# A change to a kernel

A Trainium2 kernel in raw Bass for eight cores. Each change is traced through the code before it is run; then its result is given, and at the end why.

## The inputs

From the reference program:

~~~python
D_MODEL = 2048
BATCH = 8
SEQ = 2048
DEPTH = 2
N_META = 16
MLSTM_W = D_MODEL // 2
CONV_W = D_MODEL - MLSTM_W
MLSTM_HEADS = 4
DV = MLSTM_W // MLSTM_HEADS
DQK = DV // 2
QK_W = MLSTM_HEADS * DQK
CHUNK = 64
CONV_K = 3
D_FF = -(-8 * D_MODEL // (3 * 256)) * 256
GATE_CAP = 15.0
EPS = 1e-6
SPLIT_SIZES = (QK_W, QK_W, MLSTM_W, MLSTM_W, MLSTM_HEADS, MLSTM_HEADS, CONV_W, CONV_W, CONV_W)
D_IN = sum(SPLIT_SIZES)
kernel_name = "hymba_mlstm_shortconv_swiglu"
def setup_inputs(seed: int = 0) -> dict:
    key = jax.random.key(seed)
    ks = jax.random.split(key, 14)
    nrm = lambda k, shape, s: jax.random.normal(k, shape, jnp.float32) * s
    gain = lambda k, shape: 1.0 + 0.02 * jax.random.normal(k, shape, jnp.float32)
    b_i = nrm(ks[4], (DEPTH, MLSTM_HEADS), 0.1)
    b_f = 3.0 + nrm(ks[5], (DEPTH, MLSTM_HEADS), 0.5)
    return {
        "x": nrm(ks[0], (BATCH, SEQ, D_MODEL), 1.0),
        "meta_tokens": nrm(ks[1], (N_META, D_MODEL), 1.0),
        "norm_mix_w": gain(ks[2], (DEPTH, D_MODEL)),
        "w_in": nrm(ks[3], (DEPTH, D_MODEL, D_IN), D_MODEL ** -0.5),
        "b_gates": jnp.concatenate([b_i, b_f], axis=-1),
        "conv_w": nrm(ks[6], (DEPTH, CONV_K, CONV_W), CONV_K ** -0.5),
        "mlstm_norm_w": gain(ks[7], (DEPTH, MLSTM_W)),
        "w_out": nrm(ks[8], (DEPTH, D_MODEL, D_MODEL), D_MODEL ** -0.5),
        "norm_ffn_w": gain(ks[9], (DEPTH, D_MODEL)),
        "w_gate": nrm(ks[10], (DEPTH, D_MODEL, D_FF), D_MODEL ** -0.5),
        "w_up": nrm(ks[11], (DEPTH, D_MODEL, D_FF), D_MODEL ** -0.5),
        "w_down": nrm(ks[12], (DEPTH, D_FF, D_MODEL), D_FF ** -0.5),
        "norm_final_w": gain(ks[13], (D_MODEL,)),
    }
~~~

## The kernel

This version passes the check below. Parts that the changes do not touch are left out, as marked.

~~~python
from contextlib import ExitStack
import numpy as np
import concourse.bass as bass
import concourse.mybir as mybir
from concourse.bass_utils import run_bass_kernel_spmd
F32 = mybir.dt.float32
BF16 = mybir.dt.bfloat16
F16 = mybir.dt.float16
AF = mybir.ActivationFunctionType
ALU = mybir.AluOpType
D = 2048
KC = 16
NH = 4
DQK = 128
DV = 256
DFF = 5632
NX = 1024
NM = 16
T = NX + NM
EPS = 1e-6
GATE_CAP = 15.0
C_NMW, C_NFW, C_NFIN, C_MNW, C_CVW, C_BG, NCOLS = 0, 32, 64, 80, 96, 144, 160
FF_BLOCKS = [(0, 11), (11, 11), (22, 11), (33, 11)]
GROUPS = [[(0, 260), (260, 260), (520, 260), (780, 260)], [(0, 512), (512, 512)]]
X_GROUPS = [(NM, 512), (NM + 512, 512)]
WAVES = [
    [("L", 0), ("L", 1), ("L", 2), ("L", 3), ("V", 0), ("L", 4), ("V", 1), ("L", 5), ("V", 2), ("L", 6), ("V", 3),
     ("Q", 0), ("L", 7), ("V", 4), ("Q", 1), ("L", 8), ("V", 5), ("R", 8), ("V", 6), ("Q", 2), ("V", 7), ("V", 8), ("Q", 3)],
    [("X", 2), ("X", 3), ("L", 0), ("L", 1), ("V", 0), ("L", 2), ("V", 1), ("L", 3), ("V", 2), ("S", 4), ("V", 3),
     ("L", 4), ("Q0", 0), ("S", 5), ("L", 5), ("Q1", 0), ("S", 6), ("L", 6), ("V", 4), ("S", 7), ("L", 7), ("V", 5),
     ("R", 7), ("V", 6), ("V", 7), ("Q", 1)],
]
CHUNKS = [[(0, NM)] + [(NM + 128 * i, 128) for i in range(8)], [(128 * i, 128) for i in range(8)]]
NSLOT = 4
PLANS = [
    [("v", 0), ("v", 1), ("qk", 0), ("qk", 1), ("og", 0), ("conv", 0), ("og", 1), ("qk", 2), ("v", 2), ("og", 2),
     ("conv", 1), ("qk", 3), ("v", 3), ("og", 3), ("conv", 2), ("conv", 3)],
    [("v", 0), ("qk", 0), ("og", 0), ("v", 1), ("qk", 1), ("conv", 0), ("og", 1), ("qk", 2), ("v", 2), ("og", 2),
     ("qk", 3), ("v", 3), ("og", 3), ("conv", 1), ("conv", 2), ("conv", 3)],
]
SLOT_COLS = 256
# ... lines 42 to 44 left out
    def __init__(self, bank, before, full, after):
        self.bank, self.before, self.full, self.after = bank, before, full, after
class Engine:
    def __init__(self, e):
        self.e = e
        self.past = {}
    def wait_ge(self, sem, value):
        if value > self.past.get(id(sem), 0):
            self.past[id(sem)] = value
            self.e.wait_ge(sem, value)
class Plan:
    def __init__(self):
        self.items = []
        self.full = [0] * 8
        self.empty = [0] * 8
        self.tally = dict.fromkeys(
            ("x", "rcol", "hb", "row", "sq", "acc", "silu", "mx", "fin", "og", "hm", "qtil", "cbf", "step", "tmpm", "ebc",
             "hmn", "nsq", "ep2", "cst", "num", "dc", "bka", "gates", "sqrow", "ones", "chain", "norm", "sums", "comb", "plain"), 0)
        self.ring, self.turn = list(range(8)), 0
        self.last = None
    def add(self, kind, **kw):
        kw["kind"] = kind
        self.items.append(kw)
        return kw
    def n(self, what, by=1):
        self.tally[what] += by
        return self.tally[what]
    def take(self, readers=1, fulls=1, bank=None):
        if bank is None:
            bank = self.ring[self.turn % len(self.ring)]
            self.turn += 1
        before = self.empty[bank]
        self.full[bank] += fulls
        self.empty[bank] += readers
        self.last = Use(bank, before, self.full[bank], self.empty[bank])
        return self.last
def heads_layout():
    q0, k0, v0, o0, g0, u0, b0, c0 = 0, 512, 1024, 2048, 3072, 3080, 4104, 5128
    def cols_of(base, i, w):
        return np.arange(base + i * w, base + (i + 1) * w)
    def qk(h):
        return np.concatenate([cols_of(q0, h, 128), cols_of(k0, h, 128)])
    def v(h):
        return cols_of(v0, h, 256)
    def og(h):
        return cols_of(o0, h, 256)
    def conv(p):
        a, b = 2 * p, 2 * p + 1
        return [np.concatenate([cols_of(u0, a, 128), cols_of(c0, a, 128)]),
                np.concatenate([cols_of(b0, a, 128), cols_of(u0, b, 128)]),
                np.concatenate([cols_of(c0, b, 128), cols_of(b0, b, 128)])]
# ... lines 96 to 98 left out
    for kind, i in PLANS[0]:
# ... lines 100 to 108 left out
    for hf in range(2):
# ... lines 110 to 118 left out
ALLK = list(range(KC))
MIXK = list(range(8, KC)) + list(range(8))
def make_plan():
    p = Plan()
    cur = {"hf": 0, "groups": GROUPS[0], "chunks": CHUNKS[0]}
# ... lines 124 to 126 left out
    norm_of, comb_used, sums_of, comb_of = {}, {}, {}, {}
    hb_of, mxn_of, fin_of, acc_of = {}, {}, {}, {}
    ready = {}
    def over(t0, n):
        return [g for g, (a, m) in enumerate(cur["groups"]) if t0 < a + m and a < t0 + n]
    def tiles_over(t0, n):
        return [c for c, (a, m) in enumerate(cur["chunks"]) if t0 < a + m and a < t0 + n]
    def after(n, fn):
        state["later"].append([n, fn])
    def run_later(every=False):
        due = []
        for item in state["later"]:
            item[0] -= 1
            if item[0] <= 0 or every:
                due.append(item)
        state["later"] = [i for i in state["later"] if i not in due]
        for item in due:
            item[1]()
    ring_w = {"order": [0, 1, 2, 3], "turn": 0, "uses": [0] * 4, "held": [None] * 4, "src": iter(weight_stream())}
    def weights():
        b = ring_w["order"][ring_w["turn"] % len(ring_w["order"])]
        ring_w["turn"] += 1
        ring_w["uses"][b] += 1
        slot = {"buf": b, "load": ring_w["uses"][b], "src": next(ring_w["src"]), "last": None}
        p.add("W", slot=slot, old=ring_w["held"][b])
        ring_w["held"][b] = slot
        return slot
    def turn_weights(four):
        seq = [ring_w["order"][(ring_w["turn"] + i) % len(ring_w["order"])] for i in range(len(ring_w["order"]))]
        ring_w.update(order=seq + [3] if four else [b for b in seq if b != 3], turn=0)
    def step_ready():
        nch, s = len(cur["chunks"]), at["s"]
        if state["steps"] is None:
            return False
        t0, n = cur["chunks"][(s - 2) % nch]
        ok_c = s < 2 or at["og"] >= len(cur["groups"]) * ((s - 2) // nch) + over(t0, n)[-1]
        ok_b = not 1 <= s <= NH * nch or at["v"] >= (s - 1) // nch
        ok_a = s >= NH * nch or at["qk"] >= s // nch
        return ok_a and ok_b and ok_c
    def run_step():
        if next(state["steps"], None) is None:
            state["steps"] = None
        at["s"] += 1
    def steps_until(what, h):
        while at[what] < h:
            assert step_ready()
            run_step()
            state["credit"] -= 1.0
    def tick(weight=1.0):
        run_later()
        if state["steps"] is not None:
            state["credit"] = min(state["credit"] + state["rate"] * weight, 3.0)
            while state["credit"] >= 1.0 and step_ready():
                state["credit"] -= 1.0
                run_step()
    def source(t0, n):
        if cur["from_x"]:
            return {"tile": tile_of[tiles_over(t0, n)[-1]], "hbn": None}
        return {"tile": None, "hbn": [hb_of[k, over(t0, n)[-1]] for k in range(KC)]}
    def row_src(g):
        return row_of[g] if not cur["rows"] else cur["rows"][tiles_over(*cur["groups"][g])[-1]]
    def v_unit(h, slot, c, l):
        steps_until("B", h - 2)
        if c == len(cur["chunks"]) - 1:
            at["v"] = h
        t0, n = cur["chunks"][c]
        u = p.take(readers=2 if h == 0 else 1)
        slot["last"] = u
        ready["v", h] = u
        p.add("V", h=h, c=c, l=l, t0=t0, n=n, u=u, slot=slot, rcol=rcol_of[c], **source(t0, n))
        if h == 0:
            ready["graw"] = u
        tick(0.75)
    def unit(kind, slot, off, g, src="hb", **kw):
        t0, tn = cur["groups"][g]
        u = p.take()
        slot["last"] = u
        where = source(t0, tn) if src == "hb" else {}
        return p.add(kind, slot=slot, off=off, g=g, t0=t0, tn=tn, u=u, **where, **kw)
    def qk_units(h, slot, g):
        steps_until("A", h - 2)
        if g == len(cur["groups"]) - 1:
            at["qk"] = h
        for s in range(2):
            it = unit("QK", slot, 128 * s, g, h=h, s=s, row=row_src(g))
            ready["qk", h, g] = it["u"]
            tick()
    def og_slot(h):
        slot = weights()
# ... lines 216 to 226 left out
    def conv_pair(l, hf, q):
        ws = [weights()]
        for cc in range(2):
            c = 2 * q + cc
            ws.append(weights())
            where = [(0, 0), (0, 128), (1, 0)] if cc == 0 else [(1, 128), (2, 0), (2, 128)]
            for g in range(len(cur["groups"])):
                for i, (s, o) in enumerate(where):
                    it = unit("CONV", ws[s], o, g, c=c, i=i, l=l, hf=hf, row=row_src(g), og=p.tally["og"], sqr=p.tally["sqrow"],
                              final=g == len(cur["groups"]) - 1, before=cur["groups"][g - 1][1] if g else 0)
                    ready["conv", g] = it["u"]
                    tick()
    def gates_chain():
        p.add("GCHAIN", u=ready["graw"], q=p.n("chain"))
    def gates_sum():
        ready["gates"] = p.n("gates")
        p.add("GSUM", u=p.take(), chunks=cur["chunks"], q=p.tally["chain"])
    def mlstm_steps(l, hf):
# ... lines 245 to 250 left out
        for s in range(ns + 2):
            A = B = C = None
            if s < ns:
# ... lines 254 to 257 left out
                A = dict(h=h, c=c, t0=t0, n=n, par=h % 2, first=hf == 0 and c == 0, qk=ready["qk", h, over(t0, n)[-1]],
                         gates=ready["gates"])
            if 0 <= s - 1 < ns:
# ... lines 261 to 269 left out
                B = dict(h=h, c=c, n=n, par=h % 2, first=hf == 0 and c == 0, v=ready["v", h], nxt=nxt, ones=p.tally["ones"])
            if 0 <= s - 2 < ns:
                h, c = todo[s - 2]
                t0, n = chunks[c]
                C = dict(h=h, c=c, t0=t0, n=n, og=ready["og", h, over(t0, n)[-1]])
# ... lines 275 to 289 left out
    def square_rows():
        for g, (t0, tn) in enumerate(cur["groups"]):
            p.add("SQROW", t0=t0, tn=tn, row=row_src(g), sqr=p.n("sqrow"))
    def load(c, kind, j, nxt):
        t0, n = cur["chunks"][c]
        us = [p.take(2) for _ in range(4)]
        rcol_of[c] = p.n("rcol")
        tile_of[c] = us[3]
        p.add("LOAD", c=c, t0=t0, n=n, us=us, rcol=rcol_of[c], stage=(kind, j), x=ready["x", c], seen=ready.get(("seen", c)), half=cur["hf"])
        if c > 0:
            rows(c - 1)
        ready["stage", kind, j] = us[3], rcol_of[c]
        if nxt is not None:
            fetch_x(cur["hf"], nxt, kind, j)
    def rows(c):
        t0, n = cur["chunks"][c]
        u = p.take()
        cur["rows"][c] = u
        p.add("ROW", c=c, t0=t0, n=n, u=u, rcol=rcol_of[c])
    def fetch_x(hf, c, kind, j, old=None):
        key = (kind, j)
        p.tally[key] = p.tally.get(key, 0) + 1
        ready["x", c] = p.tally[key]
        p.add("X", hf=hf, c=c, stage=(kind, j), old=ready.get(("stage", kind, j)), pe=old, hm=p.tally["hm"])
    def store(i, hf, key, j, st, groups):
        c = i + (1 if hf == 0 else 0)
        t0, n = CHUNKS[hf][c]
        us = [p.take() for _ in range(4)]
        k = ("out", key, j)
        old = p.tally.get(k, 0)
        p.tally[k] = old + 1
        g = [g for g, (a, m) in enumerate(X_GROUPS if hf == 0 else GROUPS[1]) if t0 < a + m and a < t0 + n][-1]
        p.add("STORE", i=i, hf=hf, c=c, t0=t0, us=us, key=key, j=j, st=st, old=old, rcol=ready["rcol_out", hf, c],
              fin=ready["fin", hf, g])
        ready["seen", c] = us[2]
    def heads_phase(l, hf, loader):
        chunks, groups = cur["chunks"], cur["groups"]
# ... lines 327 to 370 left out
        def qk_slot(h):
            w = weights()
            for g in range(len(groups)):
                qk_units(h, w, g)
        def v_slot(h):
            w = weights()
            for c in range(len(chunks)):
                v_unit(h, w, c, l)
        do = {"qk": qk_slot, "v": v_slot, "og": og_slot, "conv": lambda i: conv_pair(l, hf, i)}
        for kind, i in PLANS[l][4 if loader is not None else 2:]:
            do[kind](i)
        while state["steps"] is not None:
            run_step()
        state["credit"] = 0.0
    def norm_row(g):
        t0, tn = cur["groups"][g]
        row_of[g] = ("row", p.n("row"))
        p.add("NROW", g=g, t0=t0, tn=tn, u=p.take(), acc=acc_of[g])
    def norm_col(g, out=None):
        cs = [c for c, (t0, n) in enumerate(cur["chunks"]) if over(t0, n) and over(t0, n)[-1] == g]
        parts = [[c] for c in cs if cur["chunks"][c][1] < 128] + [[c for c in cs if cur["chunks"][c][1] == 128]]
        parts = [q for q in parts if q]
        chunks = [cur["chunks"][c] for c in cs]
        p.add("NCOL", cs=cs, chunks=chunks, parts=parts, u=p.take(len(parts)), acc=acc_of[g],
              size=[cur["chunks"][q[0]][1] for q in parts])
        for q in parts:
            k = p.n("rcol")
            for c in q:
                rcol_of[c] = k
                if out is not None:
                    ready["rcol_out", out, c] = k
    def residual(kind, slot, off, f, g, squares, **kw):
        it = unit(kind, slot, off, g, src="mx", f=f, squares=squares, **kw)
        if squares:
            it["sq"] = p.n("sq")
            it["first"] = f == 0
            if f:
                it["acc"] = p.n("acc")
                it["si"] = it["acc"] % 3
            acc_of[g] = p.tally["acc"]
        return it
    def late():
        return 2 if len(cur["groups"]) == 2 else 3
    drips = []
    def drip(n):
        for _ in range(min(n, len(drips))):
            kind, kw = drips.pop(0)
            if kind == "NORM":
                norm_of[kw["k"], kw["g"]] = p.n("norm")
            elif kind == "SUMS":
                kw["sums"] = p.n("sums")
                sums_of[kw["which"], kw["half"], kw["pair"]] = kw["sums"]
            elif kind == "COMB":
                kw["comb"] = p.n("comb")
                comb_of[kw["which"]] = kw["comb"]
            p.add(kind, **kw)
    def outproj_phase(l):
        ng = len(cur["groups"])
        p.ring = [0, 1, 2, 3, 4]
        def out_unit(slot, f, g):
            t0, tn = cur["groups"][g]
            hm = max(ready["hm", c] for c in tiles_over(t0, tn))
            conv = ready["conv", g if ng == len(GROUPS[cur["hf"]]) else len(GROUPS[cur["hf"]]) - 1]
            residual("OUT", slot, 128 * (f % 2), f, g, True, hm=hm, conv=conv)
            if f == KC - 1:
                after(late(), lambda: norm_row(g))
                after(late(), lambda: drips.extend(("NORM", dict(k=k, g=g, l=l, t0=t0, tn=tn, row=row_of[g])) for k in range(KC)))
            tick()
            drip(2)
        norm_of.clear()
        for s in range(4):
            slot = weights()
            for n in range(2):
                for g in range(ng):
                    out_unit(slot, 2 * s + n, g)
        ws = [weights() for _ in range(4)]
        for g in range(ng):
            for n in range(8):
                out_unit(ws[n // 2], 8 + n, g)
    def ffn_phase(l, final, finish):
        groups = cur["groups"]
        ng = len(groups)
        pairs = [(g, g + 1) for g in range(0, ng, 2)]
        p.ring = list(range(8))
        turn_weights(four=False)
        plain = {}
        old = {"Y": None, "mx": p.tally["mx"], "plain": None}
        comb_used.clear()
        comb_used[0] = ring_w["held"][3]["last"]
        def norm_begun(g):
            return (KC - 1, g) in norm_of or any(kind == "NORM" and kw["g"] == g for kind, kw in drips)
        def plain_unit(slot, j, g):
            if not norm_begun(g):
                run_later(True)
            a = unit("GATE", slot, 0, g, src="hn", si=p.tally["plain"] % 3, used=plain.get(p.tally["plain"] % 3), acc=p.tally["acc"],
                     norm=[norm_of.get((k, g)) for k in range(KC)])
            tick()
            drip(3)
            while any((k, g) not in norm_of for k in range(KC)):
                drip(1)
            a["norm"] = [norm_of[k, g] for k in range(KC)]
            b = unit("UP", slot, 128, g, src="hn", si=a["si"], j=j, gate=a["u"], norm=a["norm"])
            plain[a["si"]] = b["u"]
            plain_last[g] = b["u"]
            p.n("plain")
            tick()
            drip(3)
        def sums(gb, which):
            (ta, n), (tb, _) = groups[gb - 1], groups[gb]
            for w in which:
                for h in range(2):
                    drips.append(("SUMS", dict(which=w, half=h, pair=gb // 2, ta=ta, tb=tb, n=n, norm=norm_of[KC - 1, gb],
                                               last=plain_last.get(gb))))
        def want_combined(slot, which):
            for i in range(4):
                drips.append(("COMB", dict(i=i, slot=slot, which=(which, i), buf=which % 2, used=comb_used.get(which % 2), l=l,
                                           keep=cur["hf"] == 0)))
        def quad(slot, which, j):
            for pi, (ga, gb) in enumerate(pairs):
                (ta, n), (tb, _) = groups[ga], groups[gb]
                while any((which, i) not in comb_of for i in range(4)):
                    drip(1)
                us = dict(X=p.take(2, fulls=2), Y=p.take(3, fulls=3), Z=p.take(2, fulls=2))
                it = p.add("QUAD", slot=slot, buf=which % 2, j=j, ta=ta, tb=tb, n=n, pair=pi, us=us, before=dict(old),
                           comb=[comb_of[which, i] for i in range(4)], norm=[norm_of[KC - 1, ga], norm_of[KC - 1, gb]],
                           sums=[max(sums_of[w, h, pi] for h in range(2)) for w in range(4)], pieces=[])
                slot["last"] = us["Z"]
                comb_used[which % 2] = us["Z"]
                it["silu"] = p.n("silu")
                p.n("mx", 2)
                mxn_of[j, gb], mxn_of[j, ga] = p.tally["mx"] - 1, p.tally["mx"]
                old.update(Y=us["Y"], mx=p.tally["mx"])
                for _ in range(len(drips) if pi == len(pairs) - 1 else 2):
                    if drips:
                        mark = len(p.items)
                        drip(1)
                        it["pieces"] += p.items[mark:]
# ... lines 508 to 514 left out
        which = 0
        for bi, (tb0, nb) in enumerate(FF_BLOCKS):
            last = bi == len(FF_BLOCKS) - 1
            first = 0
            if bi == 0:
                first = 3
                ws = [weights() for _ in range(3)]
                slot = None
                order = [(j, g) for g in range(ng) for j in range(3)]
                if ng == 4:
                    order[6:] = [(0, 2), (1, 2), (0, 3), (2, 2), (1, 3), (2, 3)]
                left = [3] * ng
                for i, (j, g) in enumerate(order):
                    if j == 0 and g % 2 == 1:
                        if not norm_begun(g):
                            run_later(True)
                        while any((k, g) not in norm_of for k in range(KC)):
                            drip(1)
                        sums(g, (0, 1, 3))
                    if i == len(order) - 1:
                        nxt = weights()
                        want_combined(nxt, which)
                    plain_unit(ws[j], j, g)
                    left[g] -= 1
                    if g % 2 == 1 and left[g] == 0:
                        sums(g, (2,))
                drip(len(drips))
                old["plain"] = p.last
            for j in range(first, nb):
# ... lines 544 to 546 left out
                if nxt is not None:
                    want_combined(nxt, which)
                quad(slot, mine, j)
            if last:
                if final:
                    finish("x")
                ring_w["held"][3] = {"last": comb_used[0]}
                turn_weights(four=True)
            for j in range(first):
                for g in range(ng):
                    mxn_of[j, g] = mxn_of[first, g]
            together = 4 if last and final else 0
            def down_unit(slot, f, g):
                it = residual("DOWN", slot, 128 * (f % 2), f, g, last, nb=nb, mxn=[mxn_of[j, g] for j in range(nb)],
                              wcol=(C_NFIN if final else C_NMW + 16) if last else None, final=final)
                if last and final:
                    it["fin"] = p.n("fin")
                    ready["fin", cur["hf"], g] = it["fin"]
                elif last:
                    it["hb"] = p.n("hb")
                    hb_of[f, g] = it["hb"]
                if last and f == KC - 1:
                    after(late(), lambda g=g: finish(g))
                tick()
            for sl in range(8 - together):
                w = weights()
                if sl == 7 and not last:
                    nxt = weights()
                    want_combined(nxt, which)
                for ft in range(2):
                    for g in range(ng):
                        down_unit(w, 2 * sl + ft, g)
                        drip(1)
            ws = [weights() for _ in range(together)]
            for g in range(ng if together else 0):
                for n in range(2 * together):
                    down_unit(ws[n // 2], 2 * (8 - together) + n, g)
                    if g == ng - 1 and 1 <= n < 5:
                        store(n - 1, cur["hf"], "sh", n - 1, ("hb", n - 1), groups)
    def both(g):
        norm_row(g)
        norm_col(g)
    for c in range(4):
        fetch_x(0, c, "st", c)
    p.add("INIT")
    for hf in range(2):
        cur.update(hf=hf, groups=GROUPS[hf], chunks=CHUNKS[hf], rows={}, from_x=True)
        def loader(kind, c, hf=hf):
            if kind == "S":
                store(c, 0, "so", c % 2, ("mx", 2 + c % 2), GROUPS[0])
            elif kind == "X":
                fetch_x(1, c, "st", c % 2, p.last)
            elif hf == 0:
                load(c, "st", c % 4, c + 4 if c + 4 < len(CHUNKS[0]) else None)
            elif c < 2:
                load(c, "qs", c, None)
            else:
                load(c, "st", c % 2, c + 2 if c < 6 else None)
# ... lines 605 to 618 left out
            def finish(g, hf=hf, l=l):
                if g == "x":
                    for c in range(2 if hf == 0 else 0):
                        fetch_x(1, c, "qs", c, p.last)
                elif l == 0:
                    both(g)
                else:
                    norm_col(g, hf)
# ... lines 627 to 633 left out
class Sems:
    def __init__(self, nc, es):
        def one(name):
            return es.enter_context(nc.semaphore(name))
# ... lines 638 to 646 left out
        self.rcol, self.row, self.hb, self.sq, self.acc, self.fin = (one(n) for n in ("rcol", "row", "hb", "sq", "acc", "fin"))
        self.silu, self.mx, self.og, self.ones, self.sqrow = (one(n) for n in ("silu", "mx", "og", "ones", "sqrow"))
        self.norm, self.sums, self.comb = (one(n) for n in ("norm", "sums", "comb"))
        self.ga, self.glf3, self.gates = (one(n) for n in ("gate_act", "glf3", "gates"))
# ... lines 651 to 653 left out
def build_nc():
    nc = bass.Bass("TRN2", target_bir_lowering=False)
    def din(name, shape):
        return nc.dram_tensor(name, shape, F32, kind="ExternalInput").ap()
# ... lines 658 to 666 left out
    out_d = nc.dram_tensor("out", [2 * NX, D], F32, kind="ExternalOutput").ap()
    keep_d = [nc.dram_tensor(f"cst_keep{l}", [128, NH * (DV + 1)], F32, kind="Internal").ap() for l in range(2)]
    plan = make_plan()
    es = ExitStack()
    with es:
        sb = lambda name, shape, dt: es.enter_context(nc.sbuf_tensor(name, shape, dt))
        hT = sb("hT", [128, KC, T], F32)
        hb = sb("hb", [128, KC, T], BF16)
        mx = sb("mx", [128, KC, T], BF16)
        wb = [sb(f"wb{i}", [128, KC * V0_COLS], BF16) for i in range(NSLOT)]
        QK_N = 2 * 2 * T
        VT_N = 2 * 9 * (DV + 2)
        qv = sb("qv", [128, QK_N + VT_N], BF16)
        SW = 516
        scr = sb("scr", [128, 3, SW], F32)
        rrow = sb("rrow", [128, T], F32)
# ... lines 683 to 709 left out
        banks = [es.enter_context(nc.psum_tensor(f"bank{i}", [128, 512], F32)) for i in range(8)]
        S = Sems(nc, es)
# ... lines 712 to 714 left out
        MBA, MBN, MBC = 5, 6, 7
# ... lines 716 to 719 left out
        acc = share[:, 0:T]
        cstate = share[:, T:T + NH * (DV + 1)].rearrange("p (a b) -> p a b", a=NH)
        combined = [t.rearrange("p (i k c) -> p i k c", i=4, k=8) for t in (wb[3][:, 0:4096], share[:, 0:2048].bitcast(BF16))]
        hn = hb[:, :, :].bitcast(F16)
        S1, S2, S4 = (t.bitcast(F16).rearrange("p (k t) -> p k t", k=8) for t in (
            qv[:, 0:4 * T], qv[:, 4 * T:8 * T], mx[:, 11:15, :].rearrange("p a b -> p (a b)")))
        c21, sA = rrow[:, 0:T // 2], rrow[:, T // 2:T]
        def source(src):
            what, l, i = src
            if what == "v0":
                return w_v0_d[l], KC * V0_COLS
            if what in ("in", "out", "gu"):
                return {"in": w_in_d, "out": w_out_d, "gu": w_gu_d}[what][l, i], KC * SLOT_COLS
            return w_dn_d[what][l, i], FF_BLOCKS[what][1] * SLOT_COLS
        def stage(where):
            kind, j = where
            if kind == "qs":
                return qv[:, 4096 * j:4096 * (j + 1)].bitcast(F32)
            src = hb if kind == "hb" else mx
            return src[:, 4 * j:4 * j + 4, :].rearrange("p a b -> p (a b)").bitcast(F32)
        def weight(slot, k, off, n):
            w = V0_COLS if slot["src"][0] == "v0" else SLOT_COLS
            return wb[slot["buf"]][:, k * w + off:k * w + off + n]
        def blocks(slot):
            v = wb[slot["buf"]][:, 0:KC * SLOT_COLS].rearrange("p (k c) -> p k c", k=KC)
            return v[:, 0:8, 0:128], v[:, 0:8, 128:256], v[:, 8:16, 0:128], v[:, 8:16, 128:256]
        def sync(e):
# ... lines 747 to 749 left out
            for it in plan.items:
                kind = it["kind"]
                if kind == "X":
# ... lines 753 to 763 left out
                    else:
                        r0 = it["hf"] * NX + 128 * (it["c"] - (1 if it["hf"] == 0 else 0))
                        src = x_d[r0:r0 + 128, :]
                    e.dma_start(out=stage(it["stage"])[0:n, 0:D], in_=src).then_inc(S.x[it["stage"]], 16)
                elif kind == "STORE":
                    for u in it["us"]:
# ... lines 770 to 783 left out
            for k, sem in S.out.items():
                sp.wait_ge(sem, 16 * plan.tally[("out",) + k])
        def gpsimd(e):
            po = Engine(e)
            for it in plan.items:
                if it["kind"] == "W":
                    slot = it["slot"]
                    if it["old"] is not None:
                        used = it["old"]["last"]
                        po.wait_ge(S.full[used.bank], used.full)
                    src, n = source(slot["src"])
                    e.dma_start(out=wb[slot["buf"]][:, 0:n], in_=src).then_inc(S.w[slot["buf"]], 16)
                elif it["kind"] == "INIT":
                    e.dma_start(out=ident_bf[:, :], in_=cst_d[:, 0:128]).then_inc(S.c_idb, 16)
                    e.dma_start(out=U_bf[:, :], in_=cst_d[:, 384:512]).then_inc(S.c_ub, 16)
        def tensor(e):
            pe = Engine(e)
            def begin(it):
                slot, u = it["slot"], it["u"]
                pe.wait_ge(S.w[slot["buf"]], 16 * slot["load"])
                pe.wait_ge(S.empty[u.bank], u.before)
            def wait_tile(it):
                if it["tile"] is not None:
                    pe.wait_ge(S.empty[it["tile"].bank], it["tile"].after)
            def from_hb(it):
                u, slot, t0, tn = it["u"], it["slot"], it["t0"], it["tn"]
                begin(it)
                wait_tile(it)
                for k in range(KC):
                    if it["hbn"] is not None:
                        pe.wait_ge(S.hb, it["hbn"][k])
                    m = e.matmul(banks[u.bank][:, 0:tn], lhsT=weight(slot, k, it["off"], 128), rhs=hb[:, k, t0:t0 + tn],
                                 start=k == 0, stop=k == KC - 1)
                m.then_inc(S.full[u.bank], 1)
            for it in plan.items:
# ... lines 819 to 821 left out
                elif kind in ("GATE", "UP"):
                    u, slot, t0, tn = it["u"], it["slot"], it["t0"], it["tn"]
                    begin(it)
                    for k in range(KC):
                        pe.wait_ge(S.norm, it["norm"][k])
                        m = e.matmul(banks[u.bank][:, 0:tn], lhsT=weight(slot, k, it["off"], 128), rhs=hn[:, k, t0:t0 + tn],
                                     start=k == 0, stop=k == KC - 1)
                    m.then_inc(S.full[u.bank], 1)
                elif kind == "QUAD":
                    slot, n, ta, tb = it["slot"], it["n"], it["ta"], it["tb"]
                    X, Y, Z = it["us"]["X"], it["us"]["Y"], it["us"]["Z"]
# ... lines 833 to 837 left out
                    def product(u, w, act, start):
                        for k in range(8):
                            m = e.matmul(banks[u.bank][:, 0:n], lhsT=w[:, k, :], rhs=act[:, k, :], start=start and k == 0, stop=k == 7,
                                         skip_group_check=True)
                        m.then_inc(S.full[u.bank], 1)
                    pe.wait_ge(S.w[slot["buf"]], 16 * slot["load"])
                    pe.wait_ge(S.empty[X.bank], X.before)
                    pe.wait_ge(S.norm, it["norm"][0])
                    product(X, B11, a11, True)
                    pe.wait_ge(S.empty[Y.bank], Y.before)
                    pe.wait_ge(S.comb, it["comb"][1])
                    pe.wait_ge(S.sums, it["sums"][1])
                    product(Y, T2, s2, True)
                    pe.wait_ge(S.empty[X.bank], X.before + 1)
                    product(X, B21, a12, False)
                    pe.wait_ge(S.empty[Y.bank], Y.before + 1)
                    pe.wait_ge(S.comb, it["comb"][2])
                    pe.wait_ge(S.sums, it["sums"][2])
                    product(Y, T3, s3, False)
                    pe.wait_ge(S.empty[Z.bank], Z.before)
                    pe.wait_ge(S.comb, it["comb"][0])
                    pe.wait_ge(S.sums, it["sums"][0])
                    product(Z, T1, s1, True)
                    pe.wait_ge(S.empty[Y.bank], Y.before + 2)
                    pe.wait_ge(S.comb, it["comb"][3])
                    pe.wait_ge(S.norm, it["norm"][1])
                    product(Y, T4, a22, False)
                    pe.wait_ge(S.empty[Z.bank], Z.before + 1)
# ... lines 866 to 877 left out
                elif kind == "DOWN":
                    u, slot, t0, tn = it["u"], it["slot"], it["t0"], it["tn"]
                    begin(it)
                    for k in range(it["nb"]):
                        pe.wait_ge(S.mx, it["mxn"][k])
                        m = e.matmul(banks[u.bank][:, 0:tn], lhsT=weight(slot, k, it["off"], 128), rhs=mx[:, k, t0:t0 + tn],
                                     start=k == 0, stop=k == it["nb"] - 1)
                    m.then_inc(S.full[u.bank], 1)
                elif kind == "V":
# ... lines 887 to 890 left out
                    for k in range(KC):
                        if it["hbn"] is not None:
                            pe.wait_ge(S.hb, it["hbn"][k])
                        m = e.matmul(banks[u.bank][0:n, 0:w], lhsT=hb[:, k, t0:t0 + n], rhs=weight(slot, k, 0, w),
                                     start=k == 0, stop=k == KC - 1)
# ... lines 896 to 911 left out
                elif kind == "NROW":
                    u, t0, tn = it["u"], it["t0"], it["tn"]
                    pe.wait_ge(S.acc, it["acc"])
                    pe.wait_ge(S.empty[u.bank], u.before)
                    e.matmul(banks[u.bank][:, 0:tn], lhsT=ones_f, rhs=acc[:, t0:t0 + tn], start=True, stop=True).then_inc(S.full[u.bank], 1)
                elif kind == "NCOL":
                    u = it["u"]
                    pe.wait_ge(S.acc, it["acc"])
                    pe.wait_ge(S.empty[u.bank], u.before)
                    for c, (t0, n) in zip(it["cs"], it["chunks"]):
# ... lines 922 to 977 left out
        def vector(e):
            ve = Engine(e)
            own = [0]
            def step(ins):
                own[0] += 1
                ins.then_inc(S.v_own, 1)
            def step_done():
                ve.wait_ge(S.v_own, own[0])
            def row_ready(row):
                if isinstance(row, Use):
                    ve.wait_ge(S.empty[row.bank], row.after)
                else:
                    ve.wait_ge(S.row, row[1])
            def piece(it):
                if it is None:
                    return
                if it["kind"] == "NORM":
# ... lines 995 to 997 left out
                    e.scalar_tensor_tensor(hn[:, k, t0:t0 + tn], hT[:, k, t0:t0 + tn], cols[:, nw:nw + 1], rrow[:, t0:t0 + tn],
                                           ALU.mult, ALU.mult).then_inc(S.norm, 1)
                elif it["kind"] == "SUMS":
                    n, ta, tb, q = it["n"], it["ta"], it["tb"], slice(4 * it["half"], 4 * it["half"] + 4)
# ... lines 1002 to 1004 left out
                    if it["which"] == 0:
                        ve.wait_ge(S.norm, it["norm"])
                        e.tensor_tensor(s1, a21, a22, ALU.add).then_inc(S.sums, 1)
                    elif it["which"] == 1:
# ... lines 1009 to 1013 left out
                    else:
                        ve.wait_ge(S.sums, it["sums"] - 1)
                        ve.wait_ge(S.full[it["last"].bank], it["last"].full)
                        e.tensor_tensor(a21, a11, a21, ALU.subtract).then_inc(S.sums, 1)
                else:
# ... lines 1019 to 1022 left out
                    if it["used"] is not None:
                        ve.wait_ge(S.full[it["used"].bank], it["used"].full)
                    elif it["keep"]:
                        ve.wait_ge(S.kout[it["l"]], 16)
                    ve.wait_ge(S.comb, it["comb"] - 1)
                    out, one, other = ((T1, B12, B11), (T2, B22, T1), (T3, B22, B12), (T4, B21, T2))[it["i"]]
                    e.tensor_tensor(out, one, other, ALU.subtract).then_inc(S.comb, 1)
            owed = []
            def add_squares():
                while owed:
                    it = owed.pop()
                    t0, tn = it["t0"], it["tn"]
                    a = acc[:, t0:t0 + tn]
                    ve.wait_ge(S.sq, it["sq"])
                    ve.wait_ge(S.acc, it["acc"] - 1)
                    e.tensor_tensor(a, a, scr[:, it["si"], 0:tn], ALU.add).then_inc(S.acc, 1)
            recent = None
            phase = None
# ... lines 1041 to 1047 left out
            for it in plan.items:
# ... lines 1049 to 1069 left out
                elif kind == "CONV":
# ... lines 1071 to 1073 left out
                    if it["i"] == 0:
# ... lines 1075 to 1085 left out
                        ve.wait_ge(S.full[u.bank], u.full)
                        e.tensor_tensor(a[:, 2:2 + tn], banks[u.bank][:, 0:tn], acc[:, t0:t0 + tn], ALU.mult).then_inc(S.empty[u.bank], 1)
                    elif it["i"] == 1:
                        ve.wait_ge(S.empty[recent.bank], recent.after)
                        ve.wait_ge(S.full[u.bank], u.full)
                        e.tensor_tensor(a[:, 2:2 + tn], banks[u.bank][:, 0:tn], a[:, 2:2 + tn], ALU.mult).then_inc(S.empty[u.bank], 1)
                    else:
# ... lines 1093 to 1095 left out
                        for j in range(2 * it["hf"]):
                            ve.wait_ge(S.out["so", j], 16 * plan.tally["out", "so", j])
                        step(e.tensor_scalar(cb, a[:, 2:2 + tn], wc[2], None, ALU.mult))
                        step_done()
# ... lines 1100 to 1109 left out
                elif kind == "UP":
                    u, t0, tn = it["u"], it["t0"], it["tn"]
                    ve.wait_ge(S.empty[it["gate"].bank], it["gate"].after)
                    ve.wait_ge(S.full[u.bank], u.full)
                    e.tensor_tensor(mx[:, it["j"], t0:t0 + tn], banks[u.bank][:, 0:tn], scr[:, it["si"], 0:tn], ALU.mult).then_inc(S.empty[u.bank], 1)
                    recent = u
                elif kind in ("NORM", "SUMS", "COMB"):
                    piece(it)
                elif kind == "QUAD":
                    n, ta, tb, j, old = it["n"], it["ta"], it["tb"], it["j"], it["before"]
                    X, Y, Z = it["us"]["X"], it["us"]["Y"], it["us"]["Z"]
# ... lines 1121 to 1142 left out
                    ve.wait_ge(S.empty[Z.bank], Z.before + 1)
                    e.tensor_tensor(mx[:, j, tb:tb + n], c21[:, 0:n], u3, ALU.mult).then_inc(S.mx, 1)
                    ve.wait_ge(S.empty[X.bank], X.after)
                    ve.wait_ge(S.empty[Z.bank], Z.after)
                    e.tensor_tensor(mx[:, j, ta:ta + n], sA[:, 0:n], u2, ALU.mult).then_inc(S.mx, 1)
                elif kind in ("OUT", "DOWN"):
                    u, t0, tn = it["u"], it["t0"], it["tn"]
# ... lines 1150 to 1166 left out
                elif kind == "LOAD":
                    t0, n = it["t0"], it["n"]
                    for kq, u in enumerate(it["us"]):
# ... lines 1170 to 1172 left out
                        if it["half"] == 1:
                            ve.wait_ge(S.out["sh", kq], 16)
                        if kq % 2 == 0:
                            e.tensor_copy(hT[:, 4 * kq:4 * kq + 4, t0:t0 + n], pv).then_inc(S.empty[u.bank], 1)
                        else:
                            ve.wait_ge(S.empty[u.bank], u.after - 1)
                        e.tensor_tensor(hb[:, 4 * kq:4 * kq + 4, t0:t0 + n], pv, wv, ALU.mult).then_inc(S.empty[u.bank], 1)
                    recent = u
                elif kind == "ROW":
# ... lines 1182 to 1186 left out
                elif kind == "SQROW":
                    r1 = rrow[:, it["t0"]:it["t0"] + it["tn"]]
                    row_ready(it["row"])
                    e.tensor_tensor(acc[:, it["t0"]:it["t0"] + it["tn"]], r1, r1, ALU.mult).then_inc(S.sqrow, 1)
                elif kind == "GCHAIN":
                    q = it["q"]
                    ve.wait_ge(S.ga, 3 * q - 2)
                    e.tensor_scalar(gli[:, :, :], gth[:, :, 0:4], GATE_CAP, None, ALU.mult)
                    ve.wait_ge(S.ga, 3 * q)
                    step(e.tensor_scalar(glf[:, :, :], glf[:, :, :], -1.0, None, ALU.mult))
                    step_done()
# ... lines 1198 to 1215 left out
                elif kind == "STEP":
# ... lines 1217 to 1253 left out
                    if B:
                        n = B["n"]
                        ve.wait_ge(S.nsq, new["nsq"])
                        e.tensor_scalar(ep[0:n, 2:3], ep[0:n, 1:2], 1.0, EPS, ALU.max, ALU.mult).then_inc(S.ep2, 1)
                    if A and not A["first"]:
                        n, t0 = A["n"], A["t0"]
# ... lines 1260 to 1269 left out
        def scalar(e):
            ac = Engine(e)
            own = [0]
            def step(ins):
                own[0] += 1
                ins.then_inc(S.a_own, 1)
            def step_done():
                ac.wait_ge(S.a_own, own[0])
            ac.wait_ge(S.init, 1)
            ac.wait_ge(S.c_cols, 16)
            for it in plan.items:
# ... lines 1281 to 1309 left out
                elif kind == "GATE":
                    u = it["u"]
                    ac.wait_ge(S.full[u.bank], u.full)
                    if it["used"] is not None:
                        ac.wait_ge(S.empty[it["used"].bank], it["used"].after)
                    ac.wait_ge(S.acc, it["acc"])
                    e.activation(scr[:, it["si"], 0:it["tn"]], banks[u.bank][:, 0:it["tn"]], AF.Silu).then_inc(S.empty[u.bank], 1)
                elif kind == "QUAD":
                    n, old = it["n"], it["before"]
                    X, Y = it["us"]["X"], it["us"]["Y"]
# ... lines 1320 to 1429 left out
def slots_of(w, kn):
    n = w.shape[1] // SLOT_COLS
    return np.ascontiguousarray(w.reshape(kn, 128, n, SLOT_COLS).transpose(2, 1, 0, 3).reshape(n, 128, kn * SLOT_COLS))
# ... lines 1433 to 1443 left out
    for i, (tb, nb) in enumerate(FF_BLOCKS):
        w[f"w_dn{i}"] = np.stack([slots_of(w_down[l][128 * tb:128 * (tb + nb)], nb) for l in range(2)])
    return w
_NC_CACHE = {}
# ... lines 1448 to 1462 left out
~~~

## The check

Each version is built for the chip and then run in the instruction-level simulator with its race detector on. The run must end, and the outputs must be finite and agree with the reference within bounds. A version can fail by a data race, a semaphore race, a deadlock, NaN or inf, wrong values, a read of memory that it has not written, or a refusal by the build. The simulator fills memory that was never written with NaN and refuses most reads of bytes that still belong to an earlier tile.

## Change 1, to the kernel above

~~~diff
--- before.py
+++ after.py
@@ -21,11 +21,12 @@
 GATE_CAP = 15.0
 C_NMW, C_NFW, C_NFIN, C_MNW, C_CVW, C_BG, NCOLS = 0, 32, 64, 80, 96, 144, 160
 FF_BLOCKS = [(0, 11), (11, 11), (22, 11), (33, 11)]
-GROUPS = [[(0, 260), (260, 260), (520, 260), (780, 260)], [(0, 512), (512, 512)]]
+GROUPS = [[(0, 348), (348, 346), (694, 346)], [(0, 512), (512, 512)]]
+FOUR = [(0, 260), (260, 260), (520, 260), (780, 260)]
 X_GROUPS = [(NM, 512), (NM + 512, 512)]
 WAVES = [
     [("L", 0), ("L", 1), ("L", 2), ("L", 3), ("V", 0), ("L", 4), ("V", 1), ("L", 5), ("V", 2), ("L", 6), ("V", 3),
-     ("Q", 0), ("L", 7), ("V", 4), ("Q", 1), ("L", 8), ("V", 5), ("R", 8), ("V", 6), ("Q", 2), ("V", 7), ("V", 8), ("Q", 3)],
+     ("Q", 0), ("L", 7), ("V", 4), ("L", 8), ("V", 5), ("R", 8), ("V", 6), ("Q", 1), ("V", 7), ("V", 8), ("Q", 2)],
     [("X", 2), ("X", 3), ("L", 0), ("L", 1), ("V", 0), ("L", 2), ("V", 1), ("L", 3), ("V", 2), ("S", 4), ("V", 3),
      ("L", 4), ("Q0", 0), ("S", 5), ("L", 5), ("Q1", 0), ("S", 6), ("L", 6), ("V", 4), ("S", 7), ("L", 7), ("V", 5),
      ("R", 7), ("V", 6), ("V", 7), ("Q", 1)],
@@ -410,7 +411,7 @@
             acc_of[g] = p.tally["acc"]
         return it
     def late():
-        return 2 if len(cur["groups"]) == 2 else 3
+        return 2
     drips = []
     def drip(n):
         for _ in range(min(n, len(drips))):
@@ -448,7 +449,8 @@
             for n in range(8):
                 out_unit(ws[n // 2], 8 + n, g)
     def ffn_phase(l, final, finish):
-        groups = cur["groups"]
+        base = cur["groups"]
+        groups = cur["groups"] = FOUR if len(base) == 3 else base
         ng = len(groups)
         pairs = [(g, g + 1) for g in range(0, ng, 2)]
         p.ring = list(range(8))
@@ -457,18 +459,24 @@
         old = {"Y": None, "mx": p.tally["mx"], "plain": None}
         comb_used.clear()
         comb_used[0] = ring_w["held"][3]["last"]
+        def bases(g):
+            t0, n = groups[g]
+            return [b for b, (a, m) in enumerate(base) if t0 < a + m and a < t0 + n]
         def norm_begun(g):
-            return (KC - 1, g) in norm_of or any(kind == "NORM" and kw["g"] == g for kind, kw in drips)
+            return all((KC - 1, b) in norm_of or any(kind == "NORM" and kw["g"] == b for kind, kw in drips) for b in bases(g))
+        def normed(k, g):
+            return max(norm_of[k, b] for b in bases(g))
+        def lacking(g):
+            return any((k, b) not in norm_of for k in range(KC) for b in bases(g))
         def plain_unit(slot, j, g):
             if not norm_begun(g):
                 run_later(True)
-            a = unit("GATE", slot, 0, g, src="hn", si=p.tally["plain"] % 3, used=plain.get(p.tally["plain"] % 3), acc=p.tally["acc"],
-                     norm=[norm_of.get((k, g)) for k in range(KC)])
+            a = unit("GATE", slot, 0, g, src="hn", si=p.tally["plain"] % 3, used=plain.get(p.tally["plain"] % 3), acc=p.tally["acc"])
             tick()
             drip(3)
-            while any((k, g) not in norm_of for k in range(KC)):
+            while lacking(g):
                 drip(1)
-            a["norm"] = [norm_of[k, g] for k in range(KC)]
+            a["norm"] = [normed(k, g) for k in range(KC)]
             b = unit("UP", slot, 128, g, src="hn", si=a["si"], j=j, gate=a["u"], norm=a["norm"])
             plain[a["si"]] = b["u"]
             plain_last[g] = b["u"]
@@ -479,7 +487,7 @@
             (ta, n), (tb, _) = groups[gb - 1], groups[gb]
             for w in which:
                 for h in range(2):
-                    drips.append(("SUMS", dict(which=w, half=h, pair=gb // 2, ta=ta, tb=tb, n=n, norm=norm_of[KC - 1, gb],
+                    drips.append(("SUMS", dict(which=w, half=h, pair=gb // 2, ta=ta, tb=tb, n=n, norm=normed(KC - 1, gb),
                                                last=plain_last.get(gb))))
         def want_combined(slot, which):
             for i in range(4):
@@ -492,7 +500,7 @@
                     drip(1)
                 us = dict(X=p.take(2, fulls=2), Y=p.take(3, fulls=3), Z=p.take(2, fulls=2))
                 it = p.add("QUAD", slot=slot, buf=which % 2, j=j, ta=ta, tb=tb, n=n, pair=pi, us=us, before=dict(old),
-                           comb=[comb_of[which, i] for i in range(4)], norm=[norm_of[KC - 1, ga], norm_of[KC - 1, gb]],
+                           comb=[comb_of[which, i] for i in range(4)], norm=[normed(KC - 1, ga), normed(KC - 1, gb)],
                            sums=[max(sums_of[w, h, pi] for h in range(2)) for w in range(4)], pieces=[])
                 slot["last"] = us["Z"]
                 comb_used[which % 2] = us["Z"]
@@ -528,7 +536,7 @@
                     if j == 0 and g % 2 == 1:
                         if not norm_begun(g):
                             run_later(True)
-                        while any((k, g) not in norm_of for k in range(KC)):
+                        while lacking(g):
                             drip(1)
                         sums(g, (0, 1, 3))
                     if i == len(order) - 1:
@@ -556,8 +564,10 @@
                 for g in range(ng):
                     mxn_of[j, g] = mxn_of[first, g]
             together = 4 if last and final else 0
+            cur["groups"] = base
             def down_unit(slot, f, g):
-                it = residual("DOWN", slot, 128 * (f % 2), f, g, last, nb=nb, mxn=[mxn_of[j, g] for j in range(nb)],
+                here = [q for q in range(ng) if g in bases(q)]
+                it = residual("DOWN", slot, 128 * (f % 2), f, g, last, nb=nb, mxn=[max(mxn_of[j, q] for q in here) for j in range(nb)],
                               wcol=(C_NFIN if final else C_NMW + 16) if last else None, final=final)
                 if last and final:
                     it["fin"] = p.n("fin")
@@ -574,15 +584,17 @@
                     nxt = weights()
                     want_combined(nxt, which)
                 for ft in range(2):
-                    for g in range(ng):
+                    for g in range(len(base)):
                         down_unit(w, 2 * sl + ft, g)
                         drip(1)
+            if not last:
+                cur["groups"] = groups
             ws = [weights() for _ in range(together)]
-            for g in range(ng if together else 0):
+            for g in range(len(base) if together else 0):
                 for n in range(2 * together):
                     down_unit(ws[n // 2], 2 * (8 - together) + n, g)
-                    if g == ng - 1 and 1 <= n < 5:
-                        store(n - 1, cur["hf"], "sh", n - 1, ("hb", n - 1), groups)
+                    if g == len(base) - 1 and 3 <= n < 7:
+                        store(n - 3, cur["hf"], "sh", n - 3, ("hb", n - 3), groups)
     def both(g):
         norm_row(g)
         norm_col(g)
~~~

### Trace

1. The diff, hunk by hunk.
- GROUPS[0]: four groups of 260 become 348/346/346, and FOUR holds the old split. Touches token ranges of hT, hb, mx, acc, rrow and scr, and PSUM widths.
- WAVES[0]: Q indices 0..3 become 0..2.
- `late()`: always 2.
- `ffn_phase` head: `cur["groups"]` becomes FOUR when the base has 3 groups.
- `bases`, `normed`, `lacking`: map an FFN group to base groups for S.norm counts. GATE gets its "norm" later.
- `sums`, `quad`, block 0: use `normed` and `lacking`.
- DOWN: `cur["groups"] = base`, with mxn as a max over the overlapping FOUR groups. FOUR is restored when not last.
- `together` and STORE: loops over base, with stores at n = 3..6.

2. Widths. Does 348 fit? A bank holds 512 fp32. scr has SW = 516, and the conv pad needs 2 + 348 = 350. The sums 348, 694 and 1040 equal T. This closes.

3. WAVES[0]. Q0 covers 0..348, whose last chunk is index 3 (272..400). L3 precedes it, and `rows(3)` is emitted by L4. Q1 covers 348..694, whose last chunk is index 6 (656..784). `rows(6)` comes with L7, which precedes Q1. Q2 ends at 1040 in chunk 8, and ("R", 8) precedes it. The dispatch of Q is left out, but three entries match three groups.

4. Which phases see three groups? STORE in half 0 indexes `ready["fin", hf, g]` by X_GROUPS, so the final layer of half 0 must run on X_GROUPS (the assignment is left out). There `len(base)` is 2 and FOUR is not used. Three groups therefore meet `outproj_phase` and `ffn_phase` in layer 0 of half 0.

5. S.norm counts. `norm_of` comes from one increasing counter, and the drips are FIFO. For FOUR[1] = 260..520 the bases are [0, 1]; for FOUR[2] = 520..780 they are [1, 2]; for FOUR[3] they are [2]. The max over bases covers every column. GATE's "norm" is set after `tick()`, but the engine functions read the items only after `make_plan` returns. This closes on `a["norm"] = [normed(k, g) for k in range(KC)]`.

6. DOWN's mx. For base 1 (348..694), `here` is FOUR 1 and 2, and the max of `mxn_of` covers both. For j < 3, `mxn_of[j, g] = mxn_of[first, g]` is filled for all four before the base loop. This closes.

7. Work deferred across the switch of `cur["groups"]`. In `out_unit` the last feature does `after(late(), lambda: norm_row(g))`, and `norm_row` begins `t0, tn = cur["groups"][g]`, read when the lambda runs. Does it always run while the base is current?
- Group 0, f = 15: the counter is set to 2, and that unit's own `tick()` makes it 1. The next unit (g = 1, n = 0) ticks to 0, so NROW gets (0, 348). Correct.
- Group 1: its first tick makes 1, and the first unit of group 2 makes 0, so NROW gets (348, 346). Correct.
- Group 2: this is the last `out_unit`. Its own tick makes 1. Only `drip(2)` follows, and the printed `outproj_phase` ends.

8. Next, `ffn_phase` executes `groups = cur["groups"] = FOUR`. The first `plain_unit(ws[0], 0, 0)` finds `norm_begun(0)` true: bases(0) is [0], and group 0's sixteen NORMs were dripped over group 1's eight units at two each. GATE is added, then `tick()` calls `run_later`, taking the counter to 0. `norm_row(2)` now reads FOUR[2], that is (520, 260), where (694, 346) was meant. A forced `run_later(True)` inside `ffn_phase` after the switch would give the same result. Only a flush in the unseen lines between the two phases could avoid it, and nothing printed does that.

9. Follow the bytes. The companion lambda captured t0 and tn in `out_unit`, so the NORM drips for g = 2 cover hn[:, k, 694:1040] and multiply by `rrow[:, t0:t0 + tn]`, which is rrow[694:1040]. The NROW item makes PE do `rhs=acc[:, t0:t0 + tn]` with 520..780. Its consumer is left out, but the item carries only that t0 and tn, so the row result covers 520..780. Columns 780..1040 of rrow never receive the FFN norm of layer 0.

10. What do those columns hold? The layer 0 mixing row: SQROW and the heads read rrow over all groups, with rows from ROW. They are written and finite, so no NaN follows. The stale factor is the reciprocal RMS before the mixer's residual, whereas the FFN needs the one after. The mixer adds an order-one term to an order-one h, so the factor is too large by a noticeable fraction for 260 of 1040 tokens. SwiGLU is roughly quadratic in it. The later normalisation does not undo a wrong FFN contribution, and the kept mLSTM state carries it on to half 1.

11. Could it deadlock first? `p.n("row")` still counts once per group, S.acc is waited at `acc_of[2]`, and the bank uses match, so the waits are met.

12. Could it race first? The misplaced row rewrites rrow[520:694] with the same statistics while NORMs of group 1 read 348..694. All sixteen of those were put in the plan before this NROW, with k = 14 and 15 after the last OUT. PE waits for `S.acc` at group 2's last square, which the vector engine adds after scalar's square, through `owed`. Where `add_squares()` is called is left out, so whether those two NORMs precede that increment is not settled. If they do, VectorE's strict FIFO queue, as the Trainium skill's TensorE page describes it, puts the reads ahead. A race stays possible.

13. Remaining places. After the last block `cur["groups"]` stays base, so the deferred `finish(g)` for layer 0 calls `both(g)` on three groups, correctly. Between blocks it returns to FOUR, and no deferred norm is pending there because `after` in `down_unit` needs `last`. The stores at n = 3..6 come after `finish(0)`, which is due at the first tick of group 1, so `rcol_out` exists. `norm_col` on three groups gives group 0 chunks 0..2, group 1 chunks 3..5 and group 2 chunks 6..8, each within accumulated columns. These close.

14. Weighing. The one firm fault is the deferred `norm_row(2)` evaluated under FOUR. On the printed lines it occurs on every schedule and leaves 260 tokens with a stale norm. A race on rrow is the second possibility, and a hidden flush between the phases is the main route to a pass. The forecast is finite but wrong outputs.

Verdict before the run: it gives wrong values (chance of passing: 14 in 100).

### Result

The version failed with a data race.

~~~text
RaceCondition: Single-core race (core 0)
WRITE(rrow) without proper synchronization with prior op READ(rrow) which is DVE instruction #747, but this WRITE is only synchronized with DVE instructions through #745.
Prior Instruction I-7407 : DVE TensorScalarPtr out=[dt.float16@hb_set+15948:[[16640, 128], [1, 346]]] in=[dt.float32@hT_set+15948:[[16640, 128], [1, 346]], dt.float32@cols_sb_set+47:[[160, 128], [1, 1]], dt.float32@rrow_set+348:[[1040, 128], [1, 346]]] op0=AluOpType.mult reverse0=False op1=AluOpType.mult reverse1=False apply_transpose=False is_tensor_scalar_addr=False is_scalar_tensor_tensor=True is_tensor_tensor_scan=False negate_second_output=False  update:S[norm]++1
Current Instruction I-1175 : ACT Activation out=[dt.float32@rrow_set+520:[[1040, 128], [1, 260]]] in=[dt.float32@bank5_set:[[512, 128], [1, 260]], dt.float32@eps_col_set:[[1, 128], [1, 1]], 0.00048828125, 0] func=ActivationFunctionType.Ln  update:S[empty5]++1
~~~

## Trying a fix

Steps 7 to 9 found it: the deferred `norm_row(2)` reads FOUR. I-1175's write at rrow+520, width 260, is that row; I-7407's read at 348, width 346, is group 1's NORM with k = 15, the overlap of step 12. The row needs the span captured in `out_unit`.

~~~diff
--- before.py
+++ after.py
@@ -384,6 +384,6 @@
             run_step()
         state["credit"] = 0.0
-    def norm_row(g):
-        t0, tn = cur["groups"][g]
+    def norm_row(g, span=None):
+        t0, tn = span or cur["groups"][g]
         row_of[g] = ("row", p.n("row"))
         p.add("NROW", g=g, t0=t0, tn=tn, u=p.take(), acc=acc_of[g])
@@ -435,5 +435,5 @@
             residual("OUT", slot, 128 * (f % 2), f, g, True, hm=hm, conv=conv)
             if f == KC - 1:
-                after(late(), lambda: norm_row(g))
+                after(late(), lambda: norm_row(g, (t0, tn)))
                 after(late(), lambda: drips.extend(("NORM", dict(k=k, g=g, l=l, t0=t0, tn=tn, row=row_of[g])) for k in range(KC)))
             tick()
~~~

NROW for group 2 now covers 694..1040, disjoint from group 1's reads of 348..694 and equal to the span of its own NORMs. Item order and every count stay as they were; `both(g)` still reads the base groups. The remaining risk is a second fault behind the race, in left-out waits that may rest on the old four groups or on `late()` being 3. The printed counts close, so a pass is likely. Chance of passing: 80 in 100.

The patched version passed the check.

The run confirms that the race is gone and the outputs agree in the simulator; the patched version was not run on a chip. The patch cures the fault, adds no wait and gives up no part of the change. `both(g)` still looks up `cur["groups"]` when the deferred `finish` runs; for layer 0 that is safe because `ffn_phase` leaves the base groups in place after its last block.

## Why change 1 failed

By the message's rule, a write must be ordered after every earlier read of the same bytes, even a read by another engine. Before the change both phases used the same groups, so each deferred row had the span of its own NORMs and was disjoint from the other groups' reads.

A chip could be harmed too: the Trainium skill's architecture page calls unsynchronised concurrent access a real hazard.

The trace in hindsight. Step 8 found the deferred lookup correctly; step 14 ranked its effects wrongly, after step 12 had left the race open. Step 12 made it depend on where `add_squares()` is called, and that dependence is real. But the printed NROW item has, beside its kind, only `g`, `t0`, `tn`, `u` and `acc`: no count of the NORM reads, so on those fields the accumulate was the likely means of putting the write after them.

`drip(2)` follows the last `out_unit`, so k = 14 and 15 come after the last OUT in the plan. No printed line makes the accumulate that `acc_of[2]` names follow them. FIFO order on VectorE orders nothing on ScalarE unless a later VectorE instruction is waited for. Step 14 then let wrong values outrank the race, and the run ended at the race.

Step 12's words that 520..694 is rewritten "with the same statistics" hold for the finished row, but do not make the overlap harmless. The message shows an Ln written into `rrow`, so a late read could meet an intermediate value.

The second effect of the lookup, the stale columns 780..1040, is not in the patched version: the same captured span removes it.

To carry over. When a change swaps a shared table between phases, check each deferred callback that reads it for the phase in which it runs. If its write range moves, test the new range against other engines' reads and writes of the same bytes that no chain of waits orders with it, and check that it still covers what its own readers read.
